# A change to a kernel

A Trainium2 kernel in raw Bass for eight cores. Each change is traced through the code before it is run; then its result is given, and at the end why.

## The inputs

From the reference program:

~~~python
D_MODEL = 1024
BATCH = 2
SEQ = 8192
DEPTH = 1
GRID_W = 64
CTX_LEN = 256
HEAD_DIM = 64
N_Q_HEADS = 8
N_KV_HEADS = 2
GQA_GROUP = N_Q_HEADS // N_KV_HEADS
WINDOW = 128
BLOCK = 128
ROPE_BASE = 10000.0
ROPE_PAIRS = HEAD_DIM // 4
N_GMLP_GROUPS = 8
GMLP_GROUP_DIM = 64
GMLP_WIDTH = N_GMLP_GROUPS * GMLP_GROUP_DIM
CHUNK = 128
FFN_HIDDEN = ((8 * D_MODEL // 3 + 255) // 256) * 256
Q_W = N_Q_HEADS * HEAD_DIM
KV_W = N_KV_HEADS * HEAD_DIM
IN_SPLITS = (Q_W, Q_W + KV_W, Q_W + 2 * KV_W, Q_W + 2 * KV_W + GMLP_WIDTH,
             Q_W + 2 * KV_W + 2 * GMLP_WIDTH, Q_W + 2 * KV_W + 2 * GMLP_WIDTH + D_MODEL)
IN_W = Q_W + 2 * KV_W + 2 * GMLP_WIDTH + 2 * D_MODEL
LN_EPS = 1e-5
NEG_INF = -1e30
DEEPNORM_ALPHA = (2 * DEPTH) ** 0.25
DEEPNORM_BETA = (8 * DEPTH) ** -0.25
kernel_name = 'hybrid_window_gqa_gmlp_dit_block'
def setup_inputs(seed: int = 0) -> dict:
    key = jax.random.key(seed)
    ks = jax.random.split(key, 21)
    f32 = jnp.float32
    def nrm(k, shape, s):
        return jax.random.normal(k, shape, f32) * s
    return {
        'x': nrm(ks[0], (BATCH, SEQ, D_MODEL), 1.0),
        'c': nrm(ks[1], (BATCH, D_MODEL), 1.0),
        'ctx': nrm(ks[2], (BATCH, CTX_LEN, D_MODEL), 1.0),
        'c_ctx': nrm(ks[3], (D_MODEL,), 1.0),
        'w_ada': nrm(ks[4], (DEPTH, D_MODEL, 6 * D_MODEL), 0.5 * D_MODEL ** -0.5),
        'b_ada': nrm(ks[5], (DEPTH, 6 * D_MODEL), 0.02),
        'w_in': nrm(ks[6], (DEPTH, D_MODEL, IN_W), D_MODEL ** -0.5),
        'attn_sink': nrm(ks[7], (DEPTH, N_Q_HEADS), 0.5),
        'gmlp_ln_g': 1.0 + nrm(ks[8], (DEPTH, GMLP_WIDTH), 0.02),
        'gmlp_ln_b': nrm(ks[9], (DEPTH, GMLP_WIDTH), 0.02),
        'w_spatial': nrm(ks[10], (DEPTH, N_GMLP_GROUPS, CHUNK, CHUNK), CHUNK ** -0.5),
        'b_spatial': 1.0 + nrm(ks[11], (DEPTH, N_GMLP_GROUPS, CHUNK), 0.02),
        'w_branch_a': nrm(ks[12], (DEPTH, Q_W, D_MODEL), Q_W ** -0.5),
        'w_branch_b': nrm(ks[13], (DEPTH, GMLP_WIDTH, D_MODEL), GMLP_WIDTH ** -0.5),
        'w_out': nrm(ks[14], (DEPTH, D_MODEL, D_MODEL), DEEPNORM_BETA * D_MODEL ** -0.5),
        'ln1_g': 1.0 + nrm(ks[15], (DEPTH, D_MODEL), 0.02),
        'ln1_b': nrm(ks[16], (DEPTH, D_MODEL), 0.02),
        'w_ffn_in': nrm(ks[17], (DEPTH, D_MODEL, 2 * FFN_HIDDEN), D_MODEL ** -0.5),
        'w_ffn_out': nrm(ks[18], (DEPTH, FFN_HIDDEN, D_MODEL), DEEPNORM_BETA * FFN_HIDDEN ** -0.5),
        'ln2_g': 1.0 + nrm(ks[19], (DEPTH, D_MODEL), 0.02),
        'ln2_b': nrm(ks[20], (DEPTH, D_MODEL), 0.02),
    }
~~~

## The kernel

This version passes the check below. Parts that the changes do not touch are left out, as marked.

~~~python
import numpy as np
from contextlib import ExitStack
import concourse.bass as bass
import concourse.mybir as mybir
from concourse.bass_utils import run_bass_kernel_spmd
F32 = mybir.dt.float32
BF16 = mybir.dt.bfloat16
AF = mybir.ActivationFunctionType
ALU = mybir.AluOpType
NCORES = 8
D = 1024
T = 2048
NT = 16
TH = 2304
# ... lines 15 to 17 left out
NF = 22
FG = 2
NR = NF // FG
ALPHA = 2.0 ** 0.25
EPS = 1e-5
# ... lines 23 to 25 left out
class Sched:
# ... lines 27 to 35 left out
        flat = []
# ... lines 37 to 50 left out
    def op(self, eng, fn, deps=(), sig=True):
        ws = self._resolve(eng, deps)
        tick = None
        if sig:
            self.cnt[eng] += 1
            tick = (eng, self.cnt[eng])
        self.q[eng].append((ws, fn, eng if sig else None, 1))
        return tick
    def dma(self, eng, fn, key, deps=()):
        ws = self._resolve(eng, deps)
        self.dmacnt[key] = self.dmacnt.get(key, 0) + 16
        self.q[eng].append((ws, fn, 'dma:' + key, 16))
        return ('dma:' + key, self.dmacnt[key])
    def barrier(self):
        ticks = [(e, c) for e, c in self.cnt.items() if c > 0]
        ticks += [('dma:' + k, c) for k, c in self.dmacnt.items()]
        for e in self.ENG:
            ws = self._resolve(e, ticks)
            if ws:
                self.q[e].append((ws, None, None, 0))
    def emit(self, nc, es):
        sems = {}
        for e in self.ENG:
            sems[e] = es.enter_context(nc.semaphore("s_" + e))
        for k in self.dmacnt:
            sems['dma:' + k] = es.enter_context(nc.semaphore("d_" + k))
# ... lines 77 to 93 left out
        self.t = es.enter_context(nc.sbuf_tensor("arena", [128, nbytes // 2], BF16))
# ... lines 95 to 97 left out
    def alloc(self, dtype, shape, at=None):
        esz = 4 if dtype == F32 else 2
        n = int(np.prod(shape))
        nb = (n * esz + 63) // 64 * 64
        if at is None:
            off = self.top
            self.top += nb
        else:
            off = at
        assert off + nb <= self.nbytes, ("arena overflow", off, nb, self.nbytes)
        a = self.t[:, off // 2: off // 2 + n * esz // 2]
        if dtype == F32:
            a = a.bitcast(F32)
        if len(shape) == 2:
            a = a.rearrange('p (a b) -> p a b', a=shape[0])
        elif len(shape) == 3:
            a = a.rearrange('p (a b c) -> p a b c', a=shape[0], b=shape[1])
        return a, off, nb
def run_pipeline(stages, n_items, hook=None):
    K = len(stages)
    for it in range(n_items + K - 1):
        for k in reversed(range(K)):
            i = it - k
            if 0 <= i < n_items:
                stages[k](i)
        if hook is not None:
            hook(it)
def build_nc(debug_stop=None):
    nc = bass.Bass("TRN2", target_bir_lowering=False)
    es = ExitStack()
    S = Sched()
    def din(name, shape):
        return nc.dram_tensor(name, list(shape), F32, kind="ExternalInput").ap()
    xh = din("xh", [TH, D])
# ... lines 132 to 139 left out
    wc1_d = din("wc1", [8, 128, 24 * 128])
    wout_d = din("wout", [128, 8 * 1024])
    wst_d = din("wst", [128, 8 * 128])
    bsbc_d = din("bsbc", [128, 512])
    wff1_d = din("wff1", [NR, 128, 8 * 512])
    wff2_d = din("wff2", [NR, 128, FG * 1024])
# ... lines 146 to 153 left out
    ln1g_d = din("ln1g", [128, D])
    ln1b_d = din("ln1b", [128, D])
# ... lines 156 to 158 left out
    xmid_d = nc.dram_tensor("xmid_d", [T, D], F32).ap()
    dbg = {}
    ARENA_BYTES = 212736
    A = Arena(nc, es, ARENA_BYTES)
    bank = es.enter_context(nc.psum_tensor("bank", [128, 8 * 512], F32))
    def bk(i):
        return bank[:, i * 512:(i + 1) * 512]
    def bk2(i):
        return bank[:, i * 512:(i + 2) * 512]
    def bkb(i):
        return bk(i).bitcast(BF16)
    ident, _, _ = A.alloc(BF16, [128])
    perm, _, _ = A.alloc(BF16, [128])
    masks, _, _ = A.alloc(BF16, [4, 128])
    esink, _, _ = A.alloc(F32, [8])
    modc, _, _ = A.alloc(F32, [64])
    sc, _, _ = A.alloc(BF16, [16])
    neghalf, _, _ = A.alloc(F32, [32])
    bsbc, _, _ = A.alloc(F32, [512])
    glgc, _, _ = A.alloc(F32, [4])
    glbb, _, _ = A.alloc(BF16, [512])
    g2bc, _, _ = A.alloc(F32, [1024])
    stt, _, _ = A.alloc(F32, [8, 16])
    mvr, _, _ = A.alloc(F32, [8, 8])
    st_free = [None] * 8
    epst, _, _ = A.alloc(F32, [16])
    qraw1, _, _ = A.alloc(BF16, [512])
    CONST_END = A.top
    RA = A.top
    hT, _, nbA = A.alloc(BF16, [8, TH])
    RB = A.top
    RB_SIZE = 64 * 1024
    A.top = RB + RB_SIZE
    RC = A.top
    RC_SIZE = 36 * 1024
    A.top = RC + RC_SIZE
    RD = A.top
    RD_SIZE = 32 * 1024
    A.top = RD + RD_SIZE
    RE = A.top
    RE_SIZE = ARENA_BYTES - RE
# ... lines 200 to 219 stand in the diff
        return S.dma('pool', lambda e, dst=dst, src=src: e.dma_start(out=dst, in_=src, max_dma_last_dim=4096), key, deps)
    def flat(ap):
        return ap.rearrange('p a b -> p (a b)')
    def colpos(ti):
        return {0: 2048, NT + 1: 2176}.get(ti, (ti - 1) * 128)
    o = RC
    wqk, _, nb = A.alloc(BF16, [5, 8, 128], at=o); o += nb
    wu, _, nb = A.alloc(BF16, [4, 8, 128], at=o); o += nb
    wvvb, _, nb = A.alloc(BF16, [8, 640], at=o); o += nb
    hcT, _, nb = A.alloc(BF16, [8, CTX], at=o); o += nb
    scb, _, nb = A.alloc(BF16, [8, 128], at=o); o += nb
    bslice, _, nb = A.alloc(F32, [512], at=o); o += nb
    assert o <= RC + RC_SIZE, (o - RC)
    o = RB
    wring0 = []
    for i in range(4):
        w_, _, nb = A.alloc(BF16, [8, 512], at=o); o += nb
        wring0.append(w_)
    o = RD
    xin, xnh, ropet, rt1 = [], [], [], []
    for i in range(4):
        x_, _, nb = A.alloc(F32, [D], at=o); o += nb
        xin.append(x_)
    for i in range(2):
        x_, _, nb = A.alloc(BF16, [D], at=o); o += nb
        xnh.append(x_)
    for i in range(2):
        x_, _, nb = A.alloc(F32, [2, 512], at=o); o += nb
        ropet.append(x_)
    for i in range(2):
        x_, _, nb = A.alloc(F32, [512], at=o); o += nb
        rt1.append(x_)
    assert o <= RD + RD_SIZE, (o - RD)
    cvec_f, _, _ = A.alloc(F32, [16], at=RE)
    badac, _, _ = A.alloc(F32, [64], at=RE + 64)
    g1bc, _, nb = A.alloc(F32, [1024], at=RE + 384)
    RE_FREE = RE + 384 + nb
# ... lines 257 to 259 left out
        w_, _, nb = A.alloc(BF16, [8, 512], at=o); o += nb
        wring1.append(w_)
    for i in range(2):
        w_, _, nb = A.alloc(F32, [512], at=o); o += nb
        gvb.append(w_)
    for i in range(2):
        x_, _, nb = A.alloc(BF16, [D], at=o); o += nb
# ... lines 267 to 271 left out
        x_, _, nb = A.alloc(F32, [512], at=o); o += nb
        rt2.append(x_)
    q_, _, nb = A.alloc(BF16, [512], at=o); o += nb
# ... lines 275 to 286 left out
        src = xh if kindt == 'x' else ctxb
# ... lines 288 to 294 left out
    t_m2 = S.op('pool', lambda e: e.memset(neghalf, -0.5))
    t_m3 = S.op('pool', lambda e: e.memset(epst, EPS))
# ... lines 297 to 322 left out
    fb_free = [None] * 8
    def mod_mm(blk, wb_, t_w, pm, t_bank):
        kind = colkind[blk]
        t_l = None
# ... lines 327 to 336 left out
        lo = (kind * 8 + (blk % 2) * 4) * 2
# ... lines 338 to 344 left out
    def mcol(kind, chunk, which):
        return modc4[:, kind, chunk, which:which + 1]
    dq = {'blocks': [4, 5, 6, 7, 8, 9, 10, 11], 'issued': [], 'n_issued': 0, 'n_done': 0, 'bs_free': None}
    ring1_free = [None, None]
    t_modc23 = []
# ... lines 350 to 353 left out
        slot = dq['n_issued'] % 2
        dq['n_issued'] += 1
        t_w = pool_cast_load(flat(wring1[slot]), wada[blk], 'wada_d%d' % slot, deps=[ring1_free[slot]])
        dq['issued'].append((blk, slot, t_w))
    def p0_compute(bank):
        blk, slot, t_w = dq['issued'][dq['n_done']]
# ... lines 360 to 381 left out
        fb_free[bank] = t_e
# ... lines 383 to 388 left out
        st = stt[:, i]
        mv = mvr[:, i]
        S.op('dve', lambda e: e.bn_stats(out=st[:, 0:6], in_=xin[i][:, 0:512]), deps=[t_x[(g, i)], mv_free[i]], sig=False)
        t1 = S.op('dve', lambda e: e.bn_stats(out=st[:, 6:12], in_=xin[i][:, 512:1024]))
        ln[g]['ag'][i] = S.op('dve', lambda e: e.bn_aggr(out=mv[:, 0:2], in_=st[:, 0:12]), deps=[t1])
    def ln_rstd(g):
        t1 = S.op('pool', lambda e: e.tensor_scalar(out=mvr[:, 0:4, 4:5], in0=mvr[:, 0:4, 1:2], scalar1=EPS, scalar2=None,
                                                    op0=ALU.add), deps=ln[g]['ag'])
        t2 = S.op('pool', lambda e: e.tensor_tensor(out=mvr[:, 0:4, 2:3], in0=mvr[:, 0:4, 4:5],
                                                    in1=neghalf[:, 0:4].unsqueeze(2), op=ALU.pow), deps=[t1, t_m2])
# ... lines 399 to 402 left out
        mv = mvr[:, i]
        t_n = S.op('act', lambda e, mv=mv: e.activation(out=xnh[i], in_=xin[i], func=AF.Identity, scale=mv[:, 2:3], bias=mv[:, 3:4]),
                   deps=[ln[g]['rs'], xnh_free[i]])
# ... lines 406 to 410 left out
    def tp_view(bank, half):
        return bkb(bank)[:, half * 512:(half + 1) * 512]
# ... lines 413 to 424 left out
        t_tr = ln[g][('tr', chunks[0])]
        t_ev = {}
# ... lines 427 to 457 left out
        b0 = (i % 2) * 2
# ... lines 459 to 468 left out
        kd, m, g, n_, b0, r, t_mm, t_raw = qk_open.pop(0)
# ... lines 470 to 474 left out
        t_1 = S.op('dve', lambda e, dst=rt1[r][:, 0:n_], pq=pq, rp=rp, n_=n_: e.tensor_tensor(
            out=dst, in0=pq, in1=rp[:, 0, 0:n_], op=ALU.mult), deps=[t_mm, t_raw, t_rope[g], rt_free[r]])
        t_2 = S.op('dve', lambda e, dst=rt2[r][:, 0:n_], ps_=ps_, rp=rp, n_=n_: e.tensor_tensor(
            out=dst, in0=ps_, in1=rp[:, 1, 0:n_], op=ALU.mult), deps=[t_pm])
        fb_free[b0] = t_2
        fb_free[b0 + 1] = t_2
        rope_free[g % 2] = t_2
        dst = qT[:, m, g * 512:g * 512 + n_] if kd == 'q' else kT[:, g * 512:g * 512 + n_]
        t_3 = S.op('pool', lambda e, dst=dst, a=rt1[r][:, 0:n_], b=rt2[r][:, 0:n_]: e.tensor_tensor(
            out=dst, in0=a, in1=b, op=ALU.add), deps=[t_1, t_2])
# ... lines 485 to 487 left out
        bank = 4 + cnt['u'] % 2; cnt['u'] += 1
# ... lines 489 to 493 left out
        t_e = S.op('act', lambda e, pq=pq, m=m, g=g: e.activation(
            out=guT[:, m, g * 512:(g + 1) * 512], in_=pq, func=AF.Gelu_apprx_tanh), deps=[t_mm])
        fb_free[bank] = t_e
# ... lines 497 to 507 left out
        t_e = S.op('act', lambda e, dstv=dstv, pv=pv: e.activation(
            out=dstv, in_=pv.rearrange('p (a b) -> p a b', a=2), func=AF.Copy), deps=[t_mm, t_vones, t_vcones])
        fb_free[bv] = t_e
# ... lines 511 to 525 left out
        fb_free[bvb] = t_ge
# ... lines 527 to 530 left out
        st = stt[:, 4 + r]; mv = mvr[:, 4 + r]
        t1 = S.op('dve', lambda e: e.bn_stats(out=st[:, 0:6], in_=gvb[r]), deps=[t_ge, st_free[4 + r]])
        t2 = S.op('dve', lambda e: e.bn_aggr(out=mv[:, 0:2], in_=st[:, 0:6]), deps=[t1])
        t3 = S.op('pool', lambda e: e.tensor_scalar(out=mv[:, 4:5], in0=mv[:, 1:2], scalar1=EPS, scalar2=None,
                                                    op0=ALU.add), deps=[t2])
# ... lines 536 to 540 left out
        mv = mvr[:, 4 + r]
        t_n = S.op('dve', lambda e: e.tensor_scalar(out=vn[:, mt, :], in0=gvb[r], scalar1=mv[:, 0:1], scalar2=mv[:, 2:3],
                                                    op0=ALU.subtract, op1=ALU.mult), deps=[t_rs])
# ... lines 544 to 555 left out
        pm_ = bk(blk)
        t_l = mod_mm(blk, wring0[blk], t_wada0[blk], pm_, None)
# ... lines 558 to 614 left out
    for k in range(8):
        t_mm = S.op('pe', lambda e, k=k, pq=pq: e.matmul(pq, lhsT=wqk[:, 4, k, :], rhs=hcT[:, k, :],
                                                         start=(k == 0), stop=(k == 7)),
                    deps=[fb_free[(cnt['qk'] % 2) * 2], t_hT[4]] if k == 0 else (), sig=(k == 7))
    t_kc = S.op('act', lambda e, pq=pq: e.activation(out=kcT, in_=pq, func=AF.Copy), deps=[t_mm])
# ... lines 620 to 622 left out
    assert dq['n_done'] == len(dq['blocks']) and not v_open and not qk_open
    t_modc = t_modc23
    t_g1 = [t_g[(0, 0)], t_g[(0, 1)]]
    t_g2 = [t_g[(1, 0)], t_g[(1, 1)]]
    def rstd_part(slot, deps):
        mv = mvr[:, slot]
        t4 = S.op('dve', lambda e: e.reciprocal(out=mv[:, 2:3], in_=mv[:, 4:5]), deps=[deps])
        t5 = S.op('dve', lambda e: e.scalar_tensor_tensor(out=mv[:, 3:4], in0=mv[:, 0:1], scalar=-1.0, in1=mv[:, 2:3],
                                                          op0=ALU.mult, op1=ALU.mult), deps=[t4])
        return mv[:, 0:1], mv[:, 2:3], mv[:, 3:4], t5
    S.barrier()
    o = RD
    wst, _, nb = A.alloc(BF16, [8, 128], at=o); o += nb
    NPT = 10
    PT = []
    for i in range(NPT):
        p_, _, nb = A.alloc(BF16, [8, 128], at=o); o += nb
        PT.append(p_)
    yatm = []
# ... lines 642 to 677 stand in the diff
    t_yb = [None] * NT
    sc_st = {'i': 0}
    for g in range(8):
        t_b2 = S.op('pe', lambda e, g=g: e.matmul(
            bk(6)[(g % 2) * 64:(g % 2 + 1) * 64, (g // 2) * 128:(g // 2 + 1) * 128],
            lhsT=glbb[:, g * 64:(g + 1) * 64], rhs=wst[:, g, :], start=True, stop=True),
            deps=[t_wst, T_CONST] if g == 0 else (), sig=(g == 7))
    t_bs2 = S.op('dve', lambda e: e.tensor_tensor(out=bsbc, in0=bk(6), in1=bsbc, op=ALU.add), deps=[t_b2, T_CONST])
    fb_free[6] = t_bs2
    def gmlp_tile(t):
        b0 = 6 + t % 2
        pf = bk(b0)
        for c in range(4):
            for gi in range(2):
                g = 2 * c + gi
                outp = pf[gi * 64:(gi + 1) * 64, c * 128:(c + 1) * 128]
                t_mm = S.op('pe', lambda e, outp=outp, g=g, t=t: e.matmul(
                    outp, lhsT=vn[:, t, g * 64:(g + 1) * 64], rhs=wst[:, g, :], start=True, stop=True),
                    deps=[t_wst, fb_free[b0], t_vn[t]] if (c == 0 and gi == 0) else (), sig=(c == 3 and gi == 1))
        gm[t] = t_mm
    def gmlp_out(t):
        b0 = 6 + t % 2
        r = t % 2
        for c in range(4):
            cs = slice(c * 128, (c + 1) * 128)
            t_sb = S.op('dve', lambda e, pf=bk(b0), dst=sbt[r], c=c, cs=cs: e.scalar_tensor_tensor(
                out=dst[:, cs], in0=pf[:, cs], scalar=glgc[:, c:c + 1], in1=bsbc[:, cs], op0=ALU.mult, op1=ALU.add),
# ... lines 705 to 787 left out
    for j in range(-1, NT + 1):
        nxt = j + 1 < NT
        cur = 0 <= j < NT
# ... lines 791 to 805 left out
            att_mask(j + 1, 2)
        if cur:
            att_norm(j, 0)
        if 0 <= j - 1:
            att_turn(j - 1)
        if nxt:
            att_scores(j + 1, 3)
        if cur:
            att_pv(j, 1, (0, 1))
        if nxt:
            att_scores(j + 1, 4)
# ... lines 817 to 1116 stand in the diff
    xm = []
    for i in range(NXM):
        p_, _, nb = A.alloc(F32, [D], at=o); o += nb
        xm.append(p_)
    y0 = []
    for i in range(NY):
        p_, _, nb = A.alloc(F32, [D], at=o); o += nb
        y0.append(p_)
    ln2g, _, nb = A.alloc(F32, [D], at=o); o += nb
    ln2b, _, nb = A.alloc(F32, [D], at=o); o += nb
    assert o <= RB, (o, RB)
    t_ln2 = [S.dma('sp', lambda e: e.dma_start(out=ln2g, in_=ln2g_d), 'ln2', deps=t_gu_end),
             S.dma('sp', lambda e: e.dma_start(out=ln2b, in_=ln2b_d), 'ln2')][-1]
    xm_free = [None] * NXM
    y_free = [None] * NY
    t_out = []
    tl = [dict() for _ in range(NT)]
    def xm_load(t):
        r3 = t % NXM
        tl[t]['x'] = S.dma('sp', lambda e, t=t, r3=r3: e.dma_start(out=xm[r3], in_=xmid_d[t * 128:(t + 1) * 128, :]),
                           'xm%d' % r3, deps=[t_gu_end, t_spill[t], xm_free[r3]])
    def dn_mm(t):
        b0 = (t % 4) * 2
        tl[t]['mm'] = []
        for half in range(2):
# ... lines 1142 to 1148 stand in the diff
    def dn_evac(t):
        b0 = (t % 4) * 2
        r3 = t % NXM
        y = y0[t % NY]
        sl = t % 4
        st = stt[:, sl]
        for half in range(2):
            hs = slice(half * 512, (half + 1) * 512)
            t_a = S.op('dve', lambda e, hs=hs, pd=bk(b0 + half), y=y: e.tensor_tensor(
                out=y[:, hs], in0=pd, in1=g2bc[:, hs], op=ALU.mult), deps=[tl[t]['mm'][half], t_g2, y_free[t % NY]])
            fb_free[b0 + half] = t_a
            t_b = S.op('dve', lambda e, hs=hs, x=xm[r3], y=y: e.scalar_tensor_tensor(
                out=y[:, hs], in0=x[:, hs], scalar=ALPHA, in1=y[:, hs], op0=ALU.mult, op1=ALU.add),
                deps=[t_a, tl[t]['x']])
            t_c = S.op('dve', lambda e, hs=hs, y=y, half=half, st=st: e.bn_stats(
                out=st[:, half * 6:(half + 1) * 6], in_=y[:, hs]), deps=[t_b, st_free[sl]])
        xm_free[r3] = t_b
        mv = mvr[:, sl]
        t_ag = S.op('dve', lambda e, mv=mv, st=st: e.bn_aggr(out=mv[:, 0:2], in_=st[:, 0:12]), deps=[t_c])
        tl[t]['sq'] = S.op('act', lambda e, mv=mv: e.activation(out=mv[:, 4:5], in_=mv[:, 1:2], func=AF.Sqrt,
                                                                bias=epst[:, 0:1], scale=1.0), deps=[t_ag])
    def dn_norm(t):
        y = y0[t % NY]
        _, rstd, nmr, t_r = rstd_part(t % 4, [tl[t]['sq']])
        t_n = S.op('act', lambda e, y=y, rstd=rstd, nmr=nmr: e.activation(
            out=y, in_=y, func=AF.Identity, scale=rstd, bias=nmr), deps=[t_r])
        st_free[t % 4] = t_n
        last = t == NT - 1
        for half in range(2):
            hs = slice(half * 512, (half + 1) * 512)
# ... lines 1179 to 1199 left out
def finish(nc, es, S, dbg, final_ticks):
    dbg_ticks = []
    for name, spec in dbg.items():
        ap, shape = spec[0], spec[1]
        dt_ = spec[2] if len(spec) > 2 else F32
        d = nc.dram_tensor("dbg_" + name, list(shape), dt_, kind="ExternalOutput").ap()
        dbg_ticks.append(S.dma('sp', lambda e, d=d, ap=ap: e.dma_start(out=d, in_=ap), 'dbg', deps=final_ticks))
    S.barrier()
    S.emit(nc, es)
    es.close()
    return nc
# ... lines 1211 to 1335 left out
~~~

## The check

Each version is built for the chip and then run in the instruction-level simulator with its race detector on. The run must end, and the outputs must be finite and agree with the reference within bounds. A version can fail by a data race, a semaphore race, a deadlock, NaN or inf, wrong values, a read of memory that it has not written, or a refusal by the build. The simulator fills memory that was never written with NaN and refuses most reads of bytes that still belong to an earlier tile.

## Change 1, to the kernel above

~~~diff
--- before.py
+++ after.py
@@ -200,20 +200,16 @@
     assert RE_SIZE >= 24 * 1024, RE_SIZE
     o = RB
     qT, _, nb = A.alloc(BF16, [4, T], at=o); o += nb
+    guT, _, nb = A.alloc(BF16, [4, T], at=o); o += nb
+    vn, _, nb = A.alloc(BF16, [NT, 512], at=o); o += nb
+    RK = o
     kT, _, nb = A.alloc(BF16, [TH], at=o); o += nb
     kcT, _, nb = A.alloc(BF16, [CTX], at=o); o += nb
     vaug, _, nb = A.alloc(BF16, [NTH, 2, 66], at=o); o += nb
     vcaug, _, nb = A.alloc(BF16, [2, 2, 66], at=o); o += nb
-    guT, _, nb = A.alloc(BF16, [4, T], at=o); o += nb
-    vn, _, nb = A.alloc(BF16, [NT, 512], at=o); o += nb
     RB_END = o
-    assert o <= RB + RB_SIZE, (o - RB)
-    xmid, _, _ = A.alloc(F32, [NT, D], at=RB)
-    h2T, _, _ = A.alloc(BF16, [8, T], at=RA)
-    hcT_off = None
-    yaT, _, nb1 = A.alloc(BF16, [4, T], at=RC)
-    ybT, _, nb2 = A.alloc(BF16, [4, T], at=RC + nb1)
-    merged, _, _ = A.alloc(BF16, [8, T], at=RD)
+    assert RK == RB + 48 * 1024 and o <= RB + RB_SIZE, (o - RB)
+    yaT, ybT, h2T = qT, guT, hT
     def sp_load(dst, src, key='const', deps=()):
         return S.dma('sp', lambda e, dst=dst, src=src: e.dma_start(out=dst, in_=src), key, deps)
     def pool_cast_load(dst, src, key, deps=()):
@@ -642,36 +638,34 @@
     for i in range(2):
         p_, _, nb = A.alloc(BF16, [512], at=o); o += nb
         yatm.append(p_)
+    wstage = []
+    p_, _, nb = A.alloc(F32, [512], at=o); o += nb
+    wstage.append(p_)
+    wc1_at = [RC + m * 6144 for m in range(6)] + [o, RE_FREE + 16384]
+    assert o == RD + 26 * 1024
+    p_, _, _ = A.alloc(F32, [512], at=RE_FREE + 22 * 1024)
+    wstage.append(p_)
+    woutb, _, _ = A.alloc(BF16, [8, 1024], at=RE_FREE)
+    wc1 = [A.alloc(BF16, [24, 128], at=at)[0] for at in wc1_at]
+    o = RB_END
     sbt = []
     for i in range(2):
         p_, _, nb = A.alloc(F32, [512], at=o); o += nb
         sbt.append(p_)
     dens, _, nb = A.alloc(F32, [2, 16], at=o); o += nb
     esk, _, nb = A.alloc(F32, [8], at=o); o += nb
-    wab0, _, nb = A.alloc(BF16, [8, 128], at=o); o += nb
-    assert o <= RD + RD_SIZE, (o - RD)
-    wg0, _, _ = A.alloc(BF16, [16, 128], at=RC + 32 * 1024)
-    wc1_pre = {}
-    def issue_wc1_slot0():
-        wc1_pre['t'] = [pool_cast_load(wab0.rearrange('p a b -> p (a b)'), wc1_d[0][:, 0:1024], 'wc1_0a'),
-                        pool_cast_load(wg0.rearrange('p a b -> p (a b)'), wc1_d[0][:, 1024:3072], 'wc1_0b')]
-    o = RE_FREE
-    woutb, _, nb = A.alloc(BF16, [8, 1024], at=o); o += nb
-    wstage = []
-    for i in range(2):
-        p_, _, nb = A.alloc(F32, [1024], at=o); o += nb
-        wstage.append(p_)
-    assert o <= ARENA_BYTES, (o, ARENA_BYTES)
-    t_wst = pool_cast_load(wst.rearrange('p a b -> p (a b)'), wst_d, 'wst')
+    assert o <= RB + RB_SIZE, (o - RB)
+    t_wst = pool_cast_load(flat(wst), wst_d, 'wst')
+    t_wc1 = [pool_cast_load(flat(wc1[m]), wc1_d[m], 'wc1_%d' % m) for m in range(8)]
     t_esk = S.op('act', lambda e: e.activation(out=esk, in_=esink, func=AF.Exp), deps=[T_CONST])
     ws_free = [None, None]
     wo = {'t': None}
-    def wout_step(k):
-        r = k % 2
-        t_l = S.dma('sp', lambda e, dst=wstage[r], k=k: e.dma_start(out=dst, in_=wout_d[:, k * 1024:(k + 1) * 1024]),
+    def wout_step(n):
+        r, k, hs = n % 2, n // 2, slice((n % 2) * 512, (n % 2 + 1) * 512)
+        t_l = S.dma('sp', lambda e, dst=wstage[r], n=n: e.dma_start(out=dst, in_=wout_d[:, n * 512:(n + 1) * 512]),
                     'wos%d' % r, deps=[ws_free[r]])
-        wo['t'] = S.op('pool', lambda e, k=k, src=wstage[r]: e.tensor_tensor(out=woutb[:, k, :], in0=src, in1=g1bc, op=ALU.mult),
-                       deps=[t_l] + t_g1)
+        wo['t'] = S.op('pool', lambda e, k=k, hs=hs, src=wstage[r]: e.tensor_tensor(
+            out=woutb[:, k, hs], in0=src, in1=g1bc[:, hs], op=ALU.mult), deps=[t_l] + t_g1)
         ws_free[r] = wo['t']
     fb_free = [None] * 8
     sbt_free = [None, None]
@@ -817,300 +811,231 @@
         if cur:
             att_pv(j, 1, (2, 3))
             att_norm(j, 1)
-            if 2 <= j < 10:
-                wout_step(j - 2)
-            if j == 10:
-                issue_wc1_slot0()
+            wout_step(j)
     t_wout = wo['t']
-    if debug_stop == 'B':
-        dbg['yaT'] = (yaT.rearrange('p a b -> p (a b)'), [128, 4 * T], BF16)
-        dbg['ybT'] = (ybT.rearrange('p a b -> p (a b)'), [128, 4 * T], BF16)
-        return finish(nc, es, S, dbg, t_ya + t_yb + [t_wout])
-    S.barrier()
-    o = RB
-    wc1 = []
-    t_wc1 = [None] * 8
-    for m in range(8):
-        p_, _, nb = A.alloc(BF16, [24, 128], at=o); o += nb
-        wc1.append(p_)
-        if m == 0:
-            t_wc1[m] = wc1_pre['t']
-        else:
-            t_wc1[m] = pool_cast_load(p_.rearrange('p a b -> p (a b)'), wc1_d[m], 'wc1_%d' % m)
-    def wsel(m, idx):
-        if m == 0:
-            return wab0[:, idx, :] if idx < 8 else wg0[:, idx - 8, :]
-        return wc1[m][:, idx, :]
-    sga = []
-    for i in range(4):
-        p_, _, nb = A.alloc(F32, [512], at=o); o += nb
-        sga.append(p_)
-    mt1 = []
-    for i in range(4):
-        p_, _, nb = A.alloc(F32, [512], at=o); o += nb
-        mt1.append(p_)
-    assert o <= RB + RB_SIZE, (o - RB)
-    fb_free = [None] * 8
-    sga_free = [None] * 4
-    mt_free = [None] * 4
+    t_att = [att[NT - 1]['n'], t_yb[NT - 1], att[NT - 1][('o', 1)], gm[NT - 1], t_ya[NT - 1]]
+    merged = [A.alloc(BF16, [8, 512], at=RB + 32 * 1024 + i * 8192)[0] for i in range(2)]
+    xnb = [A.alloc(BF16, [D], at=RK + i * 2048)[0] for i in range(4)]
+    sga = [A.alloc(F32, [512], at=RK + 8192 + i * 2048)[0] for i in range(4)]
+    NWK = 5
+    wk = [A.alloc(F32, [D], at=RD + i * 4096)[0] for i in range(NWK)]
+    ln1b, _, _ = A.alloc(F32, [D], at=RD + 20 * 1024)
+    ln1g, _, _ = A.alloc(F32, [D], at=RE + 384)
+    NWR = 3
+    w1 = [A.alloc(BF16, [8, 512], at=RC + i * 8192)[0] for i in range(NWR)]
+    sgb = [A.alloc(F32, [512], at=RC + 24 * 1024 + i * 2048)[0] for i in range(2)]
+    act_at = [RB + f * 4096 for f in range(16)] + [RD + f * 4096 for f in range(6)]
+    act = [A.alloc(BF16, [T], at=at)[0] for at in act_at]
+    w2_at = [RC + 28 * 1024, RC + 32 * 1024, RD + 24 * 1024, RD + 28 * 1024] + [RE + 384 + i * 4096 for i in (1, 2, 3, 4, 5, 6, 0)]
+    w2 = [A.alloc(BF16, [FG, 1024], at=at)[0] for at in w2_at]
+    t_ln1 = [sp_load(ln1b, ln1b_d, 'ln1', [t_att]), sp_load(ln1g, ln1g_d, 'ln1', [t_wout])][-1]
+    fb_free = [s_free[0], s_free[0], s_free[1], s_free[1], o_free[0], o_free[1], fb_free[6], fb_free[7]]
+    sga_free = [[t_att]] * 4
+    merged_free = [[t_att]] * 2
+    wk_free = [[t_att]] * NWK
+    xnb_free = [[t_att]] * 4
     t_merged = {}
-    ui = 0
-    for m in range(8):
-        wm = wc1[m]
-        t_w = t_wc1[m]
-        for tg in range(4):
-            bs_ = (ui % 2) * 4
-            r2 = (ui % 2) * 2
-            ui += 1
-            pa, pb_, pga, pgb = bk(bs_), bk(bs_ + 1), bk(bs_ + 2), bk(bs_ + 3)
-            tok = slice(tg * 512, (tg + 1) * 512)
-            htok = tok
+    t_h2 = [[] for _ in range(4)]
+    t_spill = [None] * NT
+    c1 = {}
+    c2 = [dict() for _ in range(NT)]
+    def c1_pe(tg, m):
+        tok = slice(tg * 512, (tg + 1) * 512)
+        w = wc1[m]
+        d = c1[(tg, m)] = {}
+        for name, bank, lo, n, src, dep in (
+                ('ga', 0, 8, 8, hT, [t_wc1[m]]), ('gb', 1, 16, 8, hT, []),
+                ('a', 2, 0, 4, yaT, t_ya[4 * tg:4 * tg + 4]), ('b', 3, 4, 4, ybT, t_yb[4 * tg:4 * tg + 4])):
+            for k in range(n):
+                t_mm = S.op('pe', lambda e, k=k, n=n, p=bk(bank), lhs=w[:, lo + k, :], rhs=src[:, k, tok]: e.matmul(
+                    p, lhsT=lhs, rhs=rhs, start=(k == 0), stop=(k == n - 1)),
+                    deps=[dep, fb_free[bank]] if k == 0 else (), sig=(k == n - 1))
+            d[name] = t_mm
+    def c1_act(tg, m):
+        d = c1[(tg, m)]
+        r = 2 * (m % 2)
+        for i, name in enumerate(('ga', 'gb')):
+            fb_free[i] = d['s' + name] = S.op('act', lambda e, dst=sga[r + i], p=bk(i): e.activation(
+                out=dst, in_=p, func=AF.Sigmoid), deps=[d[name], sga_free[r + i]])
+    def c1_out(tg, m):
+        d = c1[(tg, m)]
+        r = 2 * (m % 2)
+        for i, (name, sig) in enumerate((('a', 'sga'), ('b', 'sgb'))):
+            fb_free[2 + i] = t_p = S.op('dve', lambda e, dst=sga[r + i], p=bk(2 + i): e.tensor_tensor(
+                out=dst, in0=p, in1=dst, op=ALU.mult), deps=[d[name], d[sig]])
+        t_merged[(m, tg)] = S.op('pool', lambda e, dst=merged[tg % 2][:, m, :], a=sga[r], b=sga[r + 1]: e.tensor_tensor(
+            out=dst, in0=a, in1=b, op=ALU.add), deps=[t_p, merged_free[tg % 2]])
+        sga_free[r] = sga_free[r + 1] = t_merged[(m, tg)]
+    def c2_x(t):
+        c2[t]['x'] = S.dma('sp', lambda e, dst=wk[t % NWK], t=t: e.dma_start(out=dst, in_=xh[(t + 1) * 128:(t + 2) * 128, :]),
+                           'wk%d' % (t % NWK), deps=[wk_free[t % NWK]])
+    def c2_mm(t):
+        tg = t // 4
+        for half in range(2):
             for k in range(8):
-                t_ga = S.op('pe', lambda e, k=k, pga=pga, wm=wm, m=m, htok=htok: e.matmul(
-                    pga, lhsT=wsel(m, 8 + k), rhs=hT[:, k, htok], start=(k == 0), stop=(k == 7)),
-                    deps=[t_w, fb_free[bs_ + 2]] if k == 0 else (), sig=(k == 7))
-            for k in range(8):
-                t_gb = S.op('pe', lambda e, k=k, pgb=pgb, wm=wm, m=m, htok=htok: e.matmul(
-                    pgb, lhsT=wsel(m, 16 + k), rhs=hT[:, k, htok], start=(k == 0), stop=(k == 7)),
-                    deps=[fb_free[bs_ + 3]] if k == 0 else (), sig=(k == 7))
-            for k in range(4):
-                t_a = S.op('pe', lambda e, k=k, pa=pa, wm=wm, m=m, tok=tok: e.matmul(
-                    pa, lhsT=wsel(m, k), rhs=yaT[:, k, tok], start=(k == 0), stop=(k == 3)),
-                    deps=[fb_free[bs_]] if k == 0 else (), sig=(k == 3))
-            for k in range(4):
-                t_b = S.op('pe', lambda e, k=k, pb_=pb_, wm=wm, m=m, tok=tok: e.matmul(
-                    pb_, lhsT=wsel(m, 4 + k), rhs=ybT[:, k, tok], start=(k == 0), stop=(k == 3)),
-                    deps=[fb_free[bs_ + 1]] if k == 0 else (), sig=(k == 3))
-            t_sa = S.op('act', lambda e, dst=sga[r2], pga=pga: e.activation(out=dst, in_=pga, func=AF.Sigmoid),
-                        deps=[t_ga, sga_free[r2]])
-            t_sb = S.op('act', lambda e, dst=sga[r2 + 1], pgb=pgb: e.activation(out=dst, in_=pgb, func=AF.Sigmoid),
-                        deps=[t_gb, sga_free[r2 + 1]])
-            fb_free[bs_ + 2] = t_sa
-            fb_free[bs_ + 3] = t_sb
-            t_1 = S.op('dve', lambda e, dst=mt1[r2], pa=pa, sa=sga[r2]: e.tensor_tensor(out=dst, in0=pa, in1=sa, op=ALU.mult),
-                       deps=[t_a, t_sa, mt_free[r2]])
-            t_2 = S.op('dve', lambda e, dst=mt1[r2 + 1], pb_=pb_, sb=sga[r2 + 1]: e.tensor_tensor(out=dst, in0=pb_, in1=sb, op=ALU.mult),
-                       deps=[t_b, t_sb, mt_free[r2 + 1]])
-            fb_free[bs_] = t_1
-            fb_free[bs_ + 1] = t_2
-            sga_free[r2] = t_1
-            sga_free[r2 + 1] = t_2
-            t_3 = S.op('pool', lambda e, m=m, tok=tok, a=mt1[r2], b=mt1[r2 + 1]: e.tensor_tensor(
-                out=merged[:, m, tok], in0=a, in1=b, op=ALU.add), deps=[t_1, t_2])
-            mt_free[r2] = t_3
-            mt_free[r2 + 1] = t_3
-            t_merged[(m, tg)] = t_3
-    if debug_stop == 'C1':
-        dbg['merged'] = (merged.rearrange('p a b -> p (a b)'), [128, 8 * T], BF16)
-        return finish(nc, es, S, dbg, list(t_merged.values()) + [t_wout])
-    S.barrier()
-    o = RC
-    NXR2, NWK = 2, 4
-    xr = []
-    for i in range(NXR2):
-        x_, _, nb = A.alloc(F32, [D], at=o); o += nb
-        xr.append(x_)
-    wk = []
-    for i in range(NWK):
-        x_, _, nb = A.alloc(F32, [D], at=o); o += nb
-        wk.append(x_)
-    xnb = []
-    for i in range(2):
-        x_, _, nb = A.alloc(BF16, [D], at=o); o += nb
-        xnb.append(x_)
-    assert o <= RC + 28 * 1024, (o - RC)
-    NWR = 3
-    w1 = [None] * NWR
-    w2 = [None] * NWR
-    w1[0], _, _ = A.alloc(BF16, [8, 512], at=RC + 28 * 1024)
-    c2pre = {}
-    ln1g, ln1b = wstage[0], wstage[1]
-    fb_free = [None] * 8
-    xr_free = [None] * NXR2
-    wk_free = [None] * NWK
-    xnb_free = [None, None]
-    t_h2 = [None] * NT
-    t_xmid = [None] * NT
-    t_spill = [None] * NT
-    c2 = [dict() for _ in range(NT)]
-    def c2_s0(t):
-        r = t % NXR2
-        c2[t]['x'] = S.dma('sp', lambda e, dst=xr[r], t=t: e.dma_start(out=dst, in_=xh[(t + 1) * 128:(t + 2) * 128, :]),
-                           'xr%d' % r, deps=[xr_free[r]])
-        b0 = (t % 2) * 2
-        c2[t]['mm'] = []
+                t_mm = S.op('pe', lambda e, k=k, p=bk(4 + half), lhs=merged[tg % 2][:, k, (t % 4) * 128:(t % 4 + 1) * 128],
+                            rhs=woutb[:, k, half * 512:(half + 1) * 512]: e.matmul(
+                    p, lhsT=lhs, rhs=rhs, start=(k == 0), stop=(k == 7)),
+                    deps=[t_wout, fb_free[4 + half], [t_merged[(kk, tg)] for kk in range(8)]] if k == 0 else (), sig=(k == 7))
+            c2[t][('mm', half)] = t_mm
+        if t % 4 == 3:
+            merged_free[tg % 2] = t_mm
+    def c2_stats(t, slot, deps):
+        w = wk[t % NWK]
+        st = stt[:, slot]
+        mv = mvr[:, slot]
+        S.op('dve', lambda e: e.bn_stats(out=st[:, 0:6], in_=w[:, 0:512]), deps=[deps, st_free[slot]], sig=False)
+        t1 = S.op('dve', lambda e: e.bn_stats(out=st[:, 6:12], in_=w[:, 512:1024]))
+        t2 = S.op('dve', lambda e: e.bn_aggr(out=mv[:, 0:2], in_=st[:, 0:12]), deps=[t1])
+        t3 = S.op('pool', lambda e: e.tensor_scalar(out=mv[:, 4:5], in0=mv[:, 1:2], scalar1=EPS, scalar2=None, op0=ALU.add),
+                  deps=[t2])
+        return S.op('pool', lambda e: e.tensor_tensor(out=mv[:, 2:3], in0=mv[:, 4:5], in1=neghalf[:, 0:1], op=ALU.pow),
+                    deps=[t3, t_m2])
+    def c2_evac(t):
+        w = wk[t % NWK]
         for half in range(2):
-            pm_ = bk(b0 + half)
-            for k in range(8):
-                t_mm = S.op('pe', lambda e, k=k, pm_=pm_, t=t, half=half: e.matmul(
-                    pm_, lhsT=merged[:, k, t * 128:(t + 1) * 128], rhs=woutb[:, k, half * 512:(half + 1) * 512],
-                    start=(k == 0), stop=(k == 7)),
-                    deps=[t_wout, fb_free[b0 + half]] + [t_merged[(kk, t // 4)] for kk in range(8)] if k == 0 else (),
-                    sig=(k == 7))
-            c2[t]['mm'].append(t_mm)
-    def c2_s1(t):
-        r = t % NXR2
+            hs = slice(half * 512, (half + 1) * 512)
+            fb_free[4 + half] = t_e = S.op('dve', lambda e, p=bk(4 + half), w=w[:, hs]: e.scalar_tensor_tensor(
+                out=w, in0=w, scalar=ALPHA, in1=p, op0=ALU.mult, op1=ALU.add),
+                deps=[c2[t][('mm', half)], c2[t]['x']])
+        c2[t]['rs1'] = c2_stats(t, t % 4, [t_e])
+    def c2_norm(t, slot, key, dst, deps):
         w = wk[t % NWK]
-        b0 = (t % 2) * 2
-        for half in range(2):
-            pm_ = bk(b0 + half)
-            t_pre = S.op('dve', lambda e, pm_=pm_, r=r, half=half, w=w: e.scalar_tensor_tensor(
-                out=w[:, half * 512:(half + 1) * 512], in0=xr[r][:, half * 512:(half + 1) * 512],
-                scalar=ALPHA, in1=pm_, op0=ALU.mult, op1=ALU.add),
-                deps=[c2[t]['mm'][half], c2[t]['x'], wk_free[t % NWK]])
-            fb_free[b0 + half] = t_pre
-        xr_free[r] = t_pre
-        sl = t % 4
-        st = stt[:, sl]; mv = mvr[:, sl]
-        S.op('dve', lambda e: e.bn_stats(out=st[:, 0:6], in_=w[:, 0:512]), deps=[t_pre, st_free[sl]], sig=False)
-        t1 = S.op('dve', lambda e: e.bn_stats(out=st[:, 6:12], in_=w[:, 512:1024]))
-        c2[t]['ag1'] = S.op('dve', lambda e: e.bn_aggr(out=mv[:, 0:2], in_=st[:, 0:12]), deps=[t1])
-    def c2_s2(t):
-        mv = mvr[:, t % 4]
-        c2[t]['sq1'] = S.op('act', lambda e: e.activation(out=mv[:, 4:5], in_=mv[:, 1:2], func=AF.Sqrt, bias=epst[:, 0:1],
-                                                          scale=1.0), deps=[c2[t]['ag1'], t_m3])
-    def c2_s3(t):
-        _, _, _, c2[t]['r1'] = rstd_part(t % 4, [c2[t]['sq1']])
-    def c2_s4(t):
-        mv = mvr[:, t % 4]
+        mv = mvr[:, slot]
+        t1 = S.op('dve', lambda e: e.scalar_tensor_tensor(
+            out=mv[:, 3:4], in0=mv[:, 0:1], scalar=-1.0, in1=mv[:, 2:3], op0=ALU.mult, op1=ALU.mult), deps=[c2[t][key]])
+        st_free[slot] = t2 = S.op('act', lambda e, w=w, dst=dst: e.activation(
+            out=dst, in_=w, func=AF.Identity, scale=mv[:, 2:3], bias=mv[:, 3:4]), deps=[t1, deps])
+        return t2
+    def c2_norm1(t):
         w = wk[t % NWK]
-        c2[t]['n1'] = S.op('act', lambda e: e.activation(out=w, in_=w, func=AF.Identity, scale=mv[:, 2:3], bias=mv[:, 3:4]),
-                           deps=[c2[t]['r1']])
-        st_free[t % 4] = c2[t]['n1']
-    def c2_s5(t):
+        t_n = c2_norm(t, t % 4, 'rs1', w, ())
+        c2[t]['g'] = S.op('pool', lambda e: e.tensor_tensor(out=w, in0=w, in1=ln1g, op=ALU.mult), deps=[t_n, t_ln1])
+    def c2_xmid(t):
         w = wk[t % NWK]
-        t_g_ = S.op('pool', lambda e: e.tensor_tensor(out=xmid[:, t, :], in0=w, in1=ln1g, op=ALU.mult),
-                    deps=[c2[t]['n1'], c2pre['ln1']])
-        wk_free[t % NWK] = t_g_
-        t_xmid[t] = S.dma('pool', lambda e: e.dma_start(out=xmid[:, t, :], in_=ln1b, accum_op=ALU.add), 'xb%d' % t,
-                          deps=[t_g_, c2pre['ln1']])
-    def c2_s5w(t):
-        t_spill[t] = S.dma('sp', lambda e, t=t: e.dma_start(out=xmid_d[t * 128:(t + 1) * 128, :], in_=xmid[:, t, :]),
-                           'spill%d' % (t % 4), deps=[t_xmid[t], t_spill[t - 4] if t >= 4 else None])
-    def c2_s6(t):
-        sl = 4 + t % 4
-        st = stt[:, sl]; mv = mvr[:, sl]
-        src = xmid[:, t, :]
-        S.op('dve', lambda e: e.bn_stats(out=st[:, 0:6], in_=src[:, 0:512]), deps=[t_xmid[t], st_free[sl]], sig=False)
-        t1 = S.op('dve', lambda e: e.bn_stats(out=st[:, 6:12], in_=src[:, 512:1024]))
-        c2[t]['ag2'] = S.op('dve', lambda e: e.bn_aggr(out=mv[:, 0:2], in_=st[:, 0:12]), deps=[t1])
-    def c2_s7(t):
-        mv = mvr[:, 4 + t % 4]
-        c2[t]['sq2'] = S.op('act', lambda e: e.activation(out=mv[:, 4:5], in_=mv[:, 1:2], func=AF.Sqrt, bias=epst[:, 0:1],
-                                                          scale=1.0), deps=[c2[t]['ag2']])
-    def c2_s8(t):
-        _, _, _, c2[t]['r2'] = rstd_part(4 + t % 4, [c2[t]['sq2']])
-    def c2_s9(t):
-        mv = mvr[:, 4 + t % 4]
-        r = t % 2
-        c2[t]['n2'] = S.op('act', lambda e: e.activation(out=xnb[r], in_=xmid[:, t, :], func=AF.Identity,
-                                                         scale=mv[:, 2:3], bias=mv[:, 3:4]), deps=[c2[t]['r2'], xnb_free[r]])
-        st_free[4 + t % 4] = c2[t]['n2']
-    def c2_s10(t):
-        r = t % 2
-        ptA = bkb(4 + 2 * r)
-        ptB = bkb(5 + 2 * r)
-        for c in range(8):
-            pt = ptA if c < 4 else ptB
-            t_tr = S.op('pe', lambda e, c=c, pt=pt, src=xnb[r]: e.transpose(
-                pt[:, (c % 4) * 128:(c % 4 + 1) * 128], src[:, c * 128:(c + 1) * 128], ident),
-                deps=[c2[t]['n2'], fb_free[4 + 2 * r], fb_free[5 + 2 * r]] if c == 0 else (), sig=(c == 3 or c == 7))
-            if c == 3:
-                c2[t]['trA'] = t_tr
-        c2[t]['trB'] = t_tr
-        xnb_free[r] = t_tr
-    def c2_s11(t):
-        r = t % 2
-        ptA = bkb(4 + 2 * r)
-        ptB = bkb(5 + 2 * r)
-        for c in range(8):
-            dst = h2T[:, c, t * 128:(t + 1) * 128]
-            pt = ptA if c < 4 else ptB
-            t_ev = S.op('act', lambda e, c=c, dst=dst, pt=pt: e.activation(
-                out=dst, in_=pt[:, (c % 4) * 128:(c % 4 + 1) * 128], func=AF.Identity,
-                scale=mcol(3, c, 0), bias=mcol(2, c, 0)),
-                deps=[c2[t]['trA'], c2[t]['trB'], t_modc23] if c == 0 else (), sig=(c == 3 or c == 7))
-            if c == 3:
-                t_evA = t_ev
-        t_evB = t_ev
-        fb_free[4 + 2 * r] = t_evA
-        fb_free[5 + 2 * r] = t_evB
-        t_h2[t] = [t_evA, t_evB]
-    def c2_hook(it):
-        if it == 1:
-            c2pre['ln1'] = [sp_load(ln1g, ln1g_d, 'ln1'), sp_load(ln1b, ln1b_d, 'ln1')][-1]
-        if it == 3:
-            c2pre['w1'] = pool_cast_load(w1[0].rearrange('p a b -> p (a b)'), wff1_d[0], 'wf1_0')
-    run_pipeline([c2_s0, c2_s1, c2_s2, c2_s3, c2_s4, c2_s5, c2_s5w, c2_s6, c2_s7, c2_s8, c2_s9, c2_s10, c2_s11], NT,
-                 hook=c2_hook)
-    if debug_stop == 'C2':
-        dbg['xmid'] = (xmid.rearrange('p a b -> p (a b)'), [128, NT * D], F32)
-        dbg['h2T'] = (h2T.rearrange('p a b -> p (a b)'), [128, 8 * T], BF16)
-        return finish(nc, es, S, dbg, t_h2 + t_xmid)
-    S.barrier()
-    act, _, _ = A.alloc(BF16, [NF, T], at=RB)
-    w2, _, _ = A.alloc(BF16, [NF, 1024], at=RD)
-    assert RB + NF * T * 2 <= RC + 28 * 1024 and RD + NF * 2048 <= RE + 12 * 1024 + 64
-    o = RE + 12 * 1024 + 64
-    for i in range(1, NWR):
-        w1[i], _, nb = A.alloc(BF16, [8, 512], at=o); o += nb
-    sgb = []
-    o = RC + 24 * 1024
-    for i in range(2):
-        p_, _, nb = A.alloc(F32, [512], at=o); o += nb
-        sgb.append(p_)
-    assert o <= RC + 28 * 1024
+        t_b = S.op('dve', lambda e: e.tensor_tensor(out=w, in0=w, in1=ln1b, op=ALU.add), deps=[c2[t]['g'], t_ln1])
+        t_spill[t] = S.dma('sp', lambda e, t=t: e.dma_start(out=xmid_d[t * 128:(t + 1) * 128, :], in_=w),
+                           'spill%d' % (t % NWK), deps=[t_b])
+        c2[t]['rs2'] = c2_stats(t, 4 + t % 4, [t_b])
+    def c2_norm2(t):
+        c2[t]['n2'] = c2_norm(t, 4 + t % 4, 'rs2', xnb[t % 4], xnb_free[t % 4])
+        wk_free[t % NWK] = [c2[t]['n2'], t_spill[t]]
+    def c2_turn(g, half):
+        for i in range(4):
+            for n in range(4):
+                t_tr = S.op('pe', lambda e, i=i, c=half * 4 + n, dst=tp_view(6 + n // 2, n % 2)[:, i * 128:(i + 1) * 128]: e.transpose(
+                    dst, xnb[i][:, c * 128:(c + 1) * 128], ident),
+                    deps=[fb_free[6], fb_free[7], c2[4 * g + i]['n2']] if n == 0 else (), sig=(n == 3))
+            if half == 1:
+                xnb_free[i] = t_tr
+        c2[4 * g][('tr', half)] = t_tr
+    def c2_out(g, half):
+        cols = slice(g * 512, (g + 1) * 512)
+        for n in range(4):
+            c = half * 4 + n
+            if n < 2:
+                t_e = S.op('act', lambda e, dst=h2T[:, c, cols], src=tp_view(6, n), c=c: e.activation(
+                    out=dst, in_=src, func=AF.Identity, scale=mcol(3, c, 0), bias=mcol(2, c, 0)),
+                    deps=[c2[4 * g][('tr', half)], t_modc])
+            else:
+                t_e = S.op('dve', lambda e, dst=h2T[:, c, cols], src=tp_view(7, n - 2), c=c: e.tensor_scalar(
+                    out=dst, in0=src, scalar1=mcol(3, c, 0), scalar2=mcol(2, c, 0), op0=ALU.mult, op1=ALU.add),
+                    deps=[c2[4 * g][('tr', half)], t_modc])
+            fb_free[6 + n // 2] = t_e
+            t_h2[g].append(t_e)
     w_free = [None] * NWR
     t_w1 = [None] * NR
     t_w2 = [None] * NR
+    sg_free = [None, None]
+    t_act = {}
+    gu = {'i': 0, 'pairs': 2}
     def load_w1(r):
         slot = r % NWR
-        if r == 0:
-            t_w1[r] = c2pre['w1']
-        else:
-            t_w1[r] = pool_cast_load(w1[slot].rearrange('p a b -> p (a b)'), wff1_d[r], 'wf1_%d' % slot, deps=[w_free[slot]])
-    def load_w2(r):
-        t_w2[r] = pool_cast_load(w2[:, r * FG:(r + 1) * FG, :].rearrange('p a b -> p (a b)'), wff2_d[r], 'wf2_%d' % r)
-    fb_free = [None] * 8
-    sg_free = [None, None]
-    t_act = {}
-    gu_i = 0
-    def emit_gu_unit(r, tg, fi):
-        nonlocal gu_i
+        t_w1[r] = pool_cast_load(flat(w1[slot]), wff1_d[r], 'wf1_%d' % slot, deps=[w_free[slot]])
+    def load_w2(r, deps=()):
+        t_w2[r] = pool_cast_load(flat(w2[r]), wff2_d[r], 'wf2_%d' % r, deps)
+    def gu_pe(r, tg, fi):
         slot = r % NWR
-        f = r * FG + fi
-        b0 = (gu_i % 4) * 2
-        s_ = gu_i % 2
-        gu_i += 1
-        pg, pu = bk(b0), bk(b0 + 1)
+        b0 = (gu['i'] % gu['pairs']) * 2
+        s_ = gu['i'] % 2
+        gu['i'] += 1
         tok = slice(tg * 512, (tg + 1) * 512)
-        for k in range(8):
-            t_g_ = S.op('pe', lambda e, k=k, pg=pg, slot=slot, fi=fi, tok=tok: e.matmul(
-                pg, lhsT=w1[slot][:, k, fi * 128:(fi + 1) * 128], rhs=h2T[:, k, tok], start=(k == 0), stop=(k == 7)),
-                deps=[t_w1[r], fb_free[b0]] if k == 0 else (), sig=(k == 7))
-        for k in range(8):
-            t_u_ = S.op('pe', lambda e, k=k, pu=pu, slot=slot, fi=fi, tok=tok: e.matmul(
-                pu, lhsT=w1[slot][:, k, 256 + fi * 128:256 + (fi + 1) * 128], rhs=h2T[:, k, tok],
-                start=(k == 0), stop=(k == 7)), deps=[fb_free[b0 + 1]] if k == 0 else (), sig=(k == 7))
-        w_free[slot] = t_u_
-        t_s = S.op('act', lambda e, dst=sgb[s_], pg=pg: e.activation(out=dst, in_=pg, func=AF.Silu),
-                   deps=[t_g_, sg_free[s_]])
-        fb_free[b0] = t_s
-        t_m = S.op('dve', lambda e, f=f, tok=tok, pu=pu, sg=sgb[s_]: e.tensor_tensor(
-            out=act[:, f, tok], in0=pu, in1=sg, op=ALU.mult), deps=[t_u_, t_s])
-        fb_free[b0 + 1] = t_m
-        sg_free[s_] = t_m
-        t_act[(f, tg)] = t_m
-    for r in range(min(NWR, NR)):
-        load_w1(r)
-        load_w2(r)
-    for r in range(NR):
-        for tg in range(4):
-            for fi in range(FG):
-                emit_gu_unit(r, tg, fi)
-        if r + NWR < NR:
-            load_w1(r + NWR)
-            load_w2(r + NWR)
+        t_p = []
+        for i in range(2):
+            for k in range(8):
+                t_mm = S.op('pe', lambda e, k=k, p=bk(b0 + i), lhs=w1[slot][:, k, i * 256 + fi * 128:i * 256 + (fi + 1) * 128],
+                            rhs=h2T[:, k, tok]: e.matmul(p, lhsT=lhs, rhs=rhs, start=(k == 0), stop=(k == 7)),
+                            deps=[t_w1[r], fb_free[b0 + i], t_h2[tg]] if k == 0 else (), sig=(k == 7))
+            t_p.append(t_mm)
+        w_free[slot] = t_mm
+        return (r * FG + fi, tg, b0, s_, t_p)
+    def gu_out(u):
+        f, tg, b0, s_, t_p = u
+        tok = slice(tg * 512, (tg + 1) * 512)
+        fb_free[b0] = t_s = S.op('act', lambda e, dst=sgb[s_], p=bk(b0): e.activation(out=dst, in_=p, func=AF.Silu),
+                                 deps=[t_p[0], sg_free[s_]])
+        fb_free[b0 + 1] = sg_free[s_] = t_act[(f, tg)] = S.op('dve', lambda e, f=f, p=bk(b0 + 1), sg=sgb[s_]: e.tensor_tensor(
+            out=act[f][:, tok], in0=p, in1=sg, op=ALU.mult), deps=[t_p[1], t_s, t_spill[NT - NWK:] if f >= 16 else None])
+    steps = {}
+    def at(slot, fn, *args):
+        steps.setdefault(slot, []).append((fn, args))
+    def run(slot):
+        for fn, args in steps.pop(slot, []):
+            fn(*args)
+    N1 = 32
+    for t in range(NT):
+        u = 8 * (t // 4 + 1) + 2 * (t % 4) + 1 if t < 12 else N1 + 2 * (t - 12) + (t > 12) - (t > 12)
+        at((u - 3, 'x'), c2_x, t)
+        at((u, 'mm'), c2_mm, t)
+        at((u + 1, 'in'), c2_evac, t)
+        at((u + 2, 'in'), c2_norm1, t)
+        at((u + 2, 'end') if t < 12 else (u + 3, 'in'), c2_xmid, t)
+        at((u + 3, 'late') if t < 12 else (u + 4, 'late'), c2_norm2, t)
+        if t % 4 == 3:
+            g = t // 4
+            u2 = u + (4 if g < 2 else 5 if g == 2 else 6)
+            at((u2, 'mm'), c2_turn, g, 0)
+            at((u2 + 1, 'late'), c2_out, g, 0)
+            at((u2 + (1 if g < 2 else 2), 'mm'), c2_turn, g, 1)
+            at((u2 + (2 if g < 2 else 3), 'late'), c2_out, g, 1)
+    for u in range(N1):
+        tg, m = u // 8, u % 8
+        run((u, 'x'))
+        c1_pe(tg, m)
+        run((u, 'in'))
+        c1_act(tg, m)
+        run((u, 'late'))
+        c1_out(tg, m)
+        run((u, 'mm'))
+        run((u, 'end'))
+        if tg == 3 and m in (2, 3, 4):
+            w_free[m - 2] = c1[(3, m - 1)]['b']
+            load_w1(m - 2)
+    t_c1 = [c1[(3, 7)]['b']]
+    order = [(r, tg) for tg in (0, 1) for r in (0, 1)] + [(0, 2), (1, 2), (2, 0), (2, 1), (2, 2), (0, 3), (1, 3), (2, 3)]
+    order += [(r, tg) for r in range(NWR, NR) for tg in range(4)]
+    for n, (r, tg) in enumerate(order):
+        for fi in range(FG):
+            u = N1 + 2 * n + fi
+            run((u, 'x'))
+            unit = gu_pe(r, tg, fi)
+            run((u, 'in'))
+            run((u, 'late'))
+            gu_out(unit)
+            run((u, 'mm'))
+            run((u, 'end'))
+            if not steps:
+                gu['pairs'] = 4
+        if (r, tg) == (0, 1):
+            for i in range(4):
+                load_w2(i, [t_c1, wo['t']])
+        if tg == 3:
+            if r + NWR < NR:
+                load_w1(r + NWR)
+            if r == 2:
+                for i in range(4, NR):
+                    load_w2(i, [c2[NT - 1][('mm', 1)], c2[NT - 1]['g'], t_c1])
+    assert not steps
     t_gu_end = [w_free[(NR - 1) % NWR]]
     o = RA
     NXM, NY = 3, 3
@@ -1142,7 +1067,7 @@
             pd = bk(b0 + half)
             for f in range(NF):
                 t_mm = S.op('pe', lambda e, pd=pd, f=f, t=t, half=half: e.matmul(
-                    pd, lhsT=act[:, f, t * 128:(t + 1) * 128], rhs=w2[:, f, half * 512:(half + 1) * 512],
+                    pd, lhsT=act[f][:, t * 128:(t + 1) * 128], rhs=w2[f // FG][:, f % FG, half * 512:(half + 1) * 512],
                     start=(f == 0), stop=(f == NF - 1)),
                     deps=([fb_free[b0 + half]] if f == 0 else []) + [t_w2[f // FG], t_act[(f, t // 4)]], sig=(f == NF - 1))
             tl[t]['mm'].append(t_mm)
~~~

### Trace

1. The diff, in order.
 - Hunk 1: RB is reordered (qT, guT, vn, then kT, kcT, vaug, vcaug from RK). yaT, ybT, h2T become names for qT, guT, hT.
 - Hunk 2: wstage becomes two F32 [512] buffers. All eight wc1 slots are loaded at the start of the phase. sbt, dens and esk move to RB_END. wout_step works on 512 columns.
 - Hunk 3: barriers go. Merged has two slots, xnb four, wk five, sga four. The gate, out-projection and FFN-in phases are interleaved by a `steps` table with keys x, in, late, mm, end. act and w2 become lists of slots.
 - Hunk 4: the down matmul indexes `act[f]` and `w2[f // FG]`.

2. Space. The constants add up to 11136 bytes, so RA = 11136, RB = 48000, RC = 113536, RD = 150400, RE = 183168 and RE_SIZE = 29568. RE_FREE is RE + 4480. woutb ends at RE + 20864, wc1[7] at RE + 27008, wstage[1] at RE + 29056. The last w2 slot ends at RE + 384 + 7 * 4096 = RE + 29056. All lie below 29568.

3. RB: 3 * 16384 gives RK = RB + 49152, as asserted. Then 4608 + 512 + 4800 + 576 = 10496, and sbt, dens and esk bring it to 14784, below 16384. RD: 2048 + 20480 + 2048 + 2048 = 26624 = 26 * 1024, so that assert holds. wc1[6] ends exactly at RD + 32768.

4. Does w1 overwrite live wc1 slots? w1[0] is RC+0..8K over wc1[0] and wc1[1] (0..12K). It waits for `c1[(3, m - 1)]['b']` with m = 2, the last reader of wc1[1]. w1[1] (8..16K) touches wc1[1] and wc1[2] and waits for (3,2). w1[2] (16..24K) touches wc1[2] and wc1[3] and waits for (3,3). Closed.

5. w2[0..3] lie over wc1[4..6] and wstage[0], and wait for `t_c1` and `wo['t']`. w2[4..10] lie over woutb, wc1[7], wstage[1] and ln1g, and wait for the last out-projection matmul and the last `'g'`. These names are set by u = 40, before the loads are emitted after (2,3), at u = 55. Closed.

6. Merged, first reuse: tile 3's c2_mm is at u = 15 under 'mm' and sets `merged_free[0]`. c1_out(2,0) at u = 16 reads it. Closed by that wait.

7. wk reuse: tile t loads at u - 3. Tile 5 loads at 16; norm2 of tile 0 is emitted at 12. Tile 15 loads at 35; norm2 of tile 10 is emitted at 32. `wk_free` holds the norm2 tick and the spill tick, so the load waits for both readers. Closed.

8. xnb has four slots, indexed by `t % 4`. Does tile 4's write wait for tile 0's readers? The write is `c2_norm(t, 4 + t % 4, 'rs2', xnb[t % 4], xnb_free[t % 4])`, keyed `(u + 3, 'late')`. The readers are c2_turn(g, 0) and c2_turn(g, 1). Only the second sets the free tick: `if half == 1: xnb_free[i] = t_tr`.

9. Numbers for g = 0. Tile 3: u = 8 + 6 + 1 = 15 and u2 = 19. Turn(0,0) is at (19,'mm'), out(0,0) at (20,'late'), turn(0,1) at (20,'mm'). Tile 4: u = 16 + 0 + 1 = 17, so its norm2 is at (20,'late'). At one u the loop calls `run((u, 'late'))`, then c1_out, then `run((u, 'mm'))`. Norm2(4) is therefore emitted before turn(0,1).

10. At that moment `xnb_free[0]` is still its initial `[t_att]`, so norm2(4) waits only for attention's end and its own statistics. Does something else order it? On ACT, out(0,0) was registered first and stands ahead of norm2(4) in the queue. It waits for `('tr', 0)`, so half 0's transposes are done. Half 1's are not covered.

11. From the other side, turn(0,1) on PE waits for `fb_free[6]`, `fb_free[7]` and `c2[i]['n2']` of tiles 0 to 3. `fb_free[6]` is the ACT tick of out(0,0), just before norm2(4); `fb_free[7]` is a DVE tick. Earlier PE work at u = 20 is c1_pe, whose bank waits come from u = 19. None of these reaches norm2(4)'s tick. The Trainium skill's overview page says the engines run in parallel and synchronise only through semaphores. The ACT write of xnb[0] and the PE reads of `xnb[i][:, c * 128:(c + 1) * 128]` for c = 4..7 are unordered in both directions.

12. A middle trip, g = 1: tile 7 has u = 23, u2 = 27, half 1 at (28,'mm'); tile 8 has u = 25, norm2 at (28,'late'). The pattern repeats, although xnb_free[0] now holds turn(0,1)'s tick, which is one group old. The last such trip, g = 2: u2 = 36, turn(2,0) at (36,'mm'), turn(2,1) at (38,'mm'). Norm2(12) is at (36,'late') and norm2(13) at (38,'late'). Norm2(12) here precedes even half 0. The fault is structural, three times over.

13. Can it hang? Norm2(4) waits for nothing that turn(0,1) produces, and out(0,1) follows turn(0,1) normally. No cycle appears.

14. Remaining places. hT columns of group 0 are overwritten from u = 20, after c1 tg 0 has ended and through a chain of waits. act f >= 16 waits for the last five spills. t_h2[2] is complete at u = 39, before (0,2) at u = 40; t_h2[3] at 47, before u = 50. The attention body and `_resolve` are partly left out, so nothing is concluded from them.

15. Forecast: xnb[0] is rewritten by ACT for tile 4 while PE may still transpose tile 0's second half, with no wait between them. The detector should report this unordered pair on any schedule. Wrong values would be the consequence if the write landed first, but the race is expected to be met before the output comparison.

Verdict before the run: it fails with a data race (chance of passing: 4 in 100).

### Result

The version failed with a data race.

~~~text
RaceCondition: Single-core race (core 0)
READ(arena) without proper synchronization with prior op WRITE(arena) which is Activation instruction #254, but this READ is only synchronized with Activation instructions through #253.
Prior Instruction I-6566 : ACT Activation out=[dt.bfloat16@arena_set+48576:[[106368, 128], [1, 1024]]] in=[dt.float32@arena_set+41696:[[53184, 128], [1, 1024]], dt.float32@arena_set+2483:[[53184, 128], [1, 1]], dt.float32@arena_set+2482:[[53184, 128], [1, 1]], 0] func=ActivationFunctionType.Identity  update:S[s_act]++1
Current Instruction I-3062 :  PE Matmult out=[dt.bfloat16@bank_set+6144:[[8192, 128], [1, 128]]] in=[dt.bfloat16@arena_set:[[106368, 128], [1, 128]], dt.bfloat16@arena_set+49088:[[106368, 128], [1, 128]]] start_tensor_calc=True stop_tensor_calc=True is_transpose=True tile_size=(128, 128) tile_position=(0, 0) 
~~~

## Trying a fix

Steps 8 to 12 found this. Activation #254 reads wk[4] and writes xnb[0] at 48576, so it is norm2(4); the PE read at 49088 is turn(0,1), c = 4. Norm2 must be emitted after turn(g, 1), so that `xnb_free` holds its tick, for tiles 12 and 13 too.

~~~diff
--- before.py
+++ after.py
@@ -991,5 +991,5 @@
         at((u + 2, 'in'), c2_norm1, t)
         at((u + 2, 'end') if t < 12 else (u + 3, 'in'), c2_xmid, t)
-        at((u + 3, 'late') if t < 12 else (u + 4, 'late'), c2_norm2, t)
+        at((u + 3, 'end') if t < 12 else (max(u + 4, 38), 'end'), c2_norm2, t)
         if t % 4 == 3:
             g = t // 4
~~~

Norm2(4) and norm2(8) now follow turn(0,1) and turn(1,1) within u = 20 and 28; norm2(12) and norm2(13) follow turn(2,1) at 38. Tile 15's norm2 comes at 42, before turn(3,0) at 44. Loads into wk still come later than the norm2 that frees them, and space is unchanged. The turns wait only for earlier work, so no cycle appears. A fault hidden in the attention handover remains the main risk. Chance of passing: 75 in 100.

The patched version passed the check.

The pass confirms that the pair is gone and that no other fault stopped the run; the patched version was not run on a chip. The patch cures the fault: `c2_norm2` now takes the tick that turn(g, 1) stores, for all three trips. It gives up a little placement: norm2(12) moves from 36 to 38, and the norm2 of tiles 0 to 3, 5 to 7, 9 to 11, 14 and 15 moves from 'late' to 'end' in its own step without needing it. The 38 is fixed by hand to group 2's turn.

## Why change 1 failed

The rule comes from the code: a wait covers only a tick that is already stored when the instruction is emitted, so where the free list alone orders a slot's last reader and its next writer, that reader must be emitted before the writer looks at the list.

Before the change, `run_pipeline` kept that order: `c2_s10` of tile t ran in iteration t + 11 and `c2_s9` of tile t + 2, the slot's next writer, in iteration t + 12. Without the wait a chip could transpose tile 4's rows as tile 0's (not run).

The trace in hindsight. The forecast was right. Steps 8 to 11 decided it: the order of 'late' and 'mm', the initial tick in the free list, and the bank waits that stop just short of norm2(4).

The result shows the pair for one group only. Step 12's other trips, g = 1 and g = 2, follow from the code but were not reported.

Step 14 left the hidden attention lines and `_resolve` open, and the pass raises nothing there.

To carry over. When a pipeline is rewritten as a table of emission slots with free ticks held in Python lists, check for each reused buffer that the last reader is emitted before the next writer picks up the tick, or that another wait orders the two, including work filed under the same step.
